# A change to a kernel

A Trainium2 kernel in Tile. Each change is traced through the code before it is run; then its result is given, and at the end why.

## The inputs

From the reference program:

~~~python
D_MODEL = 1024
BATCH = 1
SEQ = 512
DEPTH = 1
CTX_LEN = 256
GRID_W = 64
EPS = 1e-6
N_MOD = 9
D_FF = 2816
GLA_HEADS = 4
GLA_DK = D_MODEL // 8
GLA_DV = D_MODEL // 4
GLA_RANK = 16
GLA_TAU = 16.0
GLA_CHUNK = 64
DIFF_HEADS = 8
DIFF_DH = D_MODEL // 16
Q_BLOCK = 128
ROPE_BASE = 10000.0
GLA_QK = GLA_HEADS * GLA_DK
GLA_V = GLA_HEADS * GLA_DV
DIFF_QK = DIFF_HEADS * 2 * DIFF_DH
DIFF_V = DIFF_HEADS * 2 * DIFF_DH
IN_SPLITS = (GLA_QK, GLA_QK, GLA_V, GLA_V, 2 * GLA_RANK, DIFF_QK, DIFF_QK, DIFF_V, 2 * D_MODEL)
IN_COLS = 2 * GLA_QK + 2 * GLA_V + 2 * GLA_RANK + 2 * DIFF_QK + DIFF_V + 2 * D_MODEL
kernel_name = 'hybrid_gla_diffattn_macaron_dit'
_drawn_inputs = setup_inputs
def setup_inputs(seed: int = 0) -> dict:
    key = jax.random.key(seed)
    ks = jax.random.split(key, 30)
    f32 = jnp.float32
    def nrm(k, shape, scale):
        return jax.random.normal(k, shape, f32) * scale
    def gain(k, shape):
        return 1.0 + 0.02 * jax.random.normal(k, shape, f32)
    L = DEPTH
    return {
        'x': nrm(ks[0], (BATCH, SEQ, D_MODEL), 1.0),
        'c': nrm(ks[1], (BATCH, D_MODEL), 1.0),
        'ctx': nrm(ks[2], (BATCH, CTX_LEN, D_MODEL), 1.0),
        'c_ctx': nrm(ks[3], (D_MODEL,), 1.0),
        'w_ada': nrm(ks[4], (L, D_MODEL, N_MOD * D_MODEL), 0.5 * D_MODEL ** -0.5),
        'b_ada': nrm(ks[5], (L, N_MOD * D_MODEL), 0.02),
        'ffn1_norm': gain(ks[6], (L, D_MODEL)),
        'ffn1_w1': nrm(ks[7], (L, D_MODEL, D_FF), D_MODEL ** -0.5),
        'ffn1_w3': nrm(ks[8], (L, D_MODEL, D_FF), D_MODEL ** -0.5),
        'ffn1_w2': nrm(ks[9], (L, D_FF, D_MODEL), D_FF ** -0.5),
        'mix_norm': gain(ks[10], (L, D_MODEL)),
        'w_in': nrm(ks[11], (L, D_MODEL, IN_COLS), D_MODEL ** -0.5),
        'gla_gate_w2': nrm(ks[12], (L, 2, GLA_RANK, GLA_QK), GLA_RANK ** -0.5),
        'gla_gate_b': nrm(ks[13], (L, 2, GLA_QK), 0.1),
        'gla_out_norm': gain(ks[14], (L, GLA_V)),
        'diff_lambda': nrm(ks[15], (L, 4, DIFF_DH), 0.1),
        'diff_out_norm': gain(ks[16], (L, DIFF_V)),
        'w_branch_gla': nrm(ks[17], (L, GLA_V, D_MODEL), GLA_V ** -0.5),
        'w_branch_diff': nrm(ks[18], (L, DIFF_V, D_MODEL), DIFF_V ** -0.5),
        'w_out': nrm(ks[19], (L, D_MODEL, D_MODEL), D_MODEL ** -0.5),
        'ffn2_norm': gain(ks[20], (L, D_MODEL)),
        'ffn2_w1': nrm(ks[21], (L, D_MODEL, D_FF), D_MODEL ** -0.5),
        'ffn2_w3': nrm(ks[22], (L, D_MODEL, D_FF), D_MODEL ** -0.5),
        'ffn2_w2': nrm(ks[23], (L, D_FF, D_MODEL), D_FF ** -0.5),
        'final_norm': gain(ks[24], (D_MODEL,)),
    }
def setup_inputs(seed=0):
    import zlib
    import numpy as np
    out = dict(_drawn_inputs(seed))
    spreads = {}
    factors = {'ffn1_norm': 8.0,
     'mix_norm': 8.0,
     'gla_gate_w2': 2.75,
     'gla_gate_b': 8.0,
     'gla_out_norm': 25.507,
     'diff_lambda': 4.778,
     'diff_out_norm': 64.0,
     'ffn2_norm': 33.562,
     'final_norm': 8.032}
    for name, (base, spread) in spreads.items():
        noise = np.random.default_rng([zlib.crc32(name.encode()), seed]).standard_normal(out[name].shape)
        drawn = base * np.exp(spread * noise) if base else spread * noise
        out[name] = jnp.asarray(drawn.astype(out[name].dtype))
    for name, factor in factors.items():
        out[name] = (out[name] * factor).astype(out[name].dtype)
    return out
~~~

## The kernel

This version passes the check below. Parts that the changes do not touch are left out, as marked.

~~~python
import math
from contextlib import ExitStack
import numpy as np
import concourse.bass as bass
import concourse.tile as tile
from concourse import mybir
from concourse.masks import make_identity
F32 = mybir.dt.float32
F32R = mybir.dt.float32r
I32 = mybir.dt.int32
U8 = mybir.dt.uint8
AF = mybir.ActivationFunctionType
ALU = mybir.AluOpType
AX = mybir.AxisListType
PSUM = bass.MemoryType.PSUM
DRAM = bass.MemoryType.DRAM
P = 128
D = 1024
KT = D // P
TL = 512
TC = 256
T = TL + TC
# ... lines 23 to 28 stand in the diff
NL = 7
CK = 128
NCK = TL // CK
CW = CK + 1
PW = NCK * CW + TC + 1
C0 = NCK * CW
WPRI = 30
RB, WB = 2, 3
NH = 5
HN = TL // 2
HF = [(0, HN), (HN, HN)]
LAM_INIT = 0.8 - 0.6 * math.exp(-0.3 * 0)
V_BADA = 0
V_FFN1 = 72
V_MIX = 80
V_FFN2 = 88
V_FIN = 96
V_GLA = 104
V_DIFF = 112
V_GB = 120
VW = 128
def layer(tc, a, out, dump=None, stop=None):
    nc = tc.nc
    V, S, G, PE, SY = nc.vector, nc.scalar, nc.gpsimd, nc.tensor, nc.sync
    es = ExitStack()
    def pool(name, bufs=1, **kw):
        return es.enter_context(tc.tile_pool(name=name, bufs=bufs, **kw))
    cst = pool("cst")
    wp = pool("wp")
    hp = pool("hp")
    ps = pool("ps", space=PSUM)
    dr = pool("dr", space=DRAM)
    def big(nm):
        return ps.tile([P, 1024], F32, tag="big", name=nm, bufs=2)
    def sm(nm):
        return ps.tile([P, 512], F32, tag="sm", name=nm, bufs=2)
    def gm(nm):
        return ps.tile([P, 512], F32, tag="gm", name=nm, bufs=2)
    uid = [0]
    def u(s):
        uid[0] += 1
        return f"{s}{uid[0]}"
    def dbg(name, ap):
        if dump is not None and name in dump:
            SY.dma_start(dump[name], ap)
    ident = cst.tile([P, P], F32, name="ident")
    make_identity(nc, ident)
    ones = cst.tile([P, P], F32, name="ones")
    V.memset(ones, 1.0)
    vec = cst.tile([P, VW], F32, name="vec")
# ... lines 79 to 88 stand in the diff
        raw = wp.tile([P, 1024], F32, tag="raw", name=u("raw"), bufs=RB)
        hi = pl.tile([P, wt], F32R, tag="whi", name=u("whi"), bufs=n)
        lo = pl.tile([P, wt], F32R, tag="wlo", name=u("wlo"), bufs=n)
        with tc.high_priority(offset=WPRI):
            SY.dma_start(raw[:, :w], src)
            S.activation(hi[:, :w], raw[:, :w], AF.Copy)
            ld = (eng or V).tensor_tensor(lo[:, :w], raw[:, :w], hi[:, :w].bitcast(F32), op=ALU.subtract)
        loaded[0] = ld.ins
        return hi, lo
    def mm3(out_, wh, wl, xh, xlo, first, last):
# ... lines 99 to 109 stand in the diff
        for i in which:
            V.tensor_tensor(mods[:, m0 * 8:m1 * 8, i], mods[:, m0 * 8:m1 * 8, i],
                            vec[:, V_BADA + m0 * 8:V_BADA + m1 * 8], op=ALU.add)
# ... lines 113 to 118 stand in the diff
        V.tensor_scalar(y.bitcast(I32), y.bitcast(I32), -1, 0x5F3759DF, op0=ALU.mult, op1=ALU.add)
        for _ in range(3):
            V.scalar_tensor_tensor(t, y, -0.5, y, op0=ALU.mult, op1=ALU.mult)
            V.tensor_tensor(t, t, v, op=ALU.mult)
            V.scalar_tensor_tensor(y, t, 1.5, y, op0=ALU.add, op1=ALU.mult)
    class Rms:
        def __init__(self, pool_, n):
            self.p, self.n, self.c = pool_, n, 0
            self.acc = pool_.tile([P, n], F32, tag="acc", name=u("acc"), bufs=2)
        def square(self):
            self.c += 1
            if self.c == 1:
                return self.acc
            self.sq = self.p.tile([P, self.n], F32, tag="sq", name=u("sq"), bufs=2)
            return self.sq
        def add(self, ap, eng=V):
            sq = self.square()
            S.activation(sq, ap, AF.Square)
# ... lines 137 to 146 stand in the diff
        def scale(self, start=None):
            nt = self.n // P
            pv = sm(u("pv"))
            with tc.issue_after(start) if start else ExitStack():
                for t in range(nt):
                    for i, q in enumerate((self.acc, self.sq)):
                        PE.matmul(pv[:, t:t + 1], q[:, t * P:(t + 1) * P], ones[:, 0:1], start=i == 0, stop=i == 1)
            v = self.p.tile([P, nt], F32, tag="rv", name=u("v"), bufs=2)
            y = self.p.tile([P, nt], F32, tag="ry", name=u("y"), bufs=2)
            V.tensor_scalar(v, pv[:, :nt], 1.0 / D, EPS, op0=ALU.mult, op1=ALU.add)
            newton(self.p, y, v, [P, nt], "nw")
            return y
        def finish(self, R, start=None, after=None):
            if not callable(R):
                R = lambda t, R=R: R[:, t * P:(t + 1) * P]
            nt = self.n // P
            y = self.scale(start)
            with tc.issue_after(after()) if after else ExitStack():
                for t in range(nt):
                    dg = self.p.tile([P, P], F32, tag="dg", name=u("dg"), bufs=3)
                    V.tensor_scalar(dg, ident, y[:, t:t + 1], None, op0=ALU.mult)
                    mm = PE.matmul(R(t), ones, dg, start=True, stop=True)
            return mm.ins
    def mod_h(pool_, x_, R, k, m, i, ai, hh, hl):
        n = x_.shape[-1]
        h = pool_.tile([P, n], F32, tag="h", name=u("h"), bufs=2)
        sh = mods[:, m * 8 + k, i:i + 1]
        V.scalar_tensor_tensor(h, x_, modA[:, ai, k:k + 1], R, op0=ALU.mult, op1=ALU.mult)
        S.activation(hh, h, AF.Identity, bias=sh)
        V.scalar_tensor_tensor(hl, h, sh, hh.bitcast(F32), op0=ALU.add, op1=ALU.subtract)
    class Parts:
        def __init__(self, lat_, ctx=None):
            self.lat, self.ctx = lat_, ctx
        def at(self, i, k, o0, n):
            if o0 < TL:
                return self.lat[i][:, k, o0:o0 + n]
            return self.ctx[:, i, k, o0 - TL:o0 - TL + n]
    def lat_parts():
        return [hp.tile([P, KT, TL], F32R, tag=t, name=u(t)) for t in ("hH", "hL")]
    def new_h():
        return Parts(lat_parts(), hp.tile([P, 2, KT, TC], F32R, tag="hC", name=u("hC")))
    def mm_k(dst, w, h, k, segs):
        wh, wl = w
        ks = slice(k * P, (k + 1) * P)
        for o0, n in segs:
            PE.matmul(dst(o0, n), wl[:, ks], h.at(0, k, o0, n), start=(k == 0), stop=False)
        for i in (1, 0):
            for o0, n in segs:
                mm = PE.matmul(dst(o0, n), wh[:, ks], h.at(i, k, o0, n), start=False,
                               stop=(k == KT - 1 and i == 0))
        return mm.ins
    class Ffn:
        def __init__(self, w13, w2, h, segs):
            self.w13, self.w2, self.h, self.segs = w13, w2, h, segs
# ... lines 201 to 221 stand in the diff
                sl = slice(o0, o0 + n)
                S.activation(s[:, sl], pts[0][:, sl], AF.Silu)
            for o0, n in parts:
                sl = slice(o0, o0 + n)
                self.mark = V.tensor_tensor(g[:, sl], s[:, sl], pts[1][:, sl], op=ALU.mult).ins
                S.activation(gh[:, sl], g[:, sl], AF.Copy)
                V.tensor_tensor(gl[:, sl], g[:, sl], gh[:, sl].bitcast(F32), op=ALU.subtract)
            self.ring[f] = (gh, gl)
        def down_w(self, f0, nf, m, eng=None, hold=None):
            off = f0 * D + m * nf * P
            return wload(self.w2[:, off:off + nf * P], nf * P, eng, hold)
        def down(self, f0, nf, m, parts, w=None):
            wh, wl = w or self.down_w(f0, nf, m)
            for x_, o0, n, gt in parts:
                pt = gm(u("dn"))
                for j in range(nf):
                    ks = slice(j * P, (j + 1) * P)
                    gh, gl = self.ring[f0 + j]
                    mm3(pt[:, :n], wh[:, ks], wl[:, ks], gh[:, o0:o0 + n], gl[:, o0:o0 + n], j == 0, j == nf - 1)
                mm = V.scalar_tensor_tensor(x_, pt[:, :n], gt, x_, op0=ALU.mult, op1=ALU.add)
            return mm.ins
        def run(self, first, parts, extra=None):
            prev = None
            for f0, nf in CHUNKS:
                for j in range(nf):
                    if f0 + j >= first:
                        self.up(f0 + j)
                    mark = self.mark
                    if j == 0 and prev is not None:
                        for m in range(KT):
                            mark = self.down(*prev, m, parts(m))
                    if extra is not None:
                        with tc.issue_after(mark):
# ... lines 255 to 277 stand in the diff
        def ada_sum(k):
# ... lines 279 to 285 stand in the diff
                mm = PE.matmul(pa[g:g + 32, :256], scT[:, kk, :], aw[:, kk, :], start=kk < 4, stop=kk >= 4,
                               tile_position=(0, g))
            ars[k] = sp_.tile([P, 256], F32, tag="ar", name=u("ar"), bufs=3)
            S.activation(ars[k], pa[:, :256], AF.Copy)
            return mm.ins
        def ada_mods(k):
            pm = sm(u("pm"))
            for q in range(2):
                PE.transpose(pm[:, q * P:(q + 1) * P], ars[k][:, q * P:(q + 1) * P], ident)
            mt = sp_.tile([P, 2, 2], F32, tag="mt", name=u("mt"), bufs=3)
            V.tensor_reduce(mt, pm[:, :256].rearrange("p (q g i) -> p q i g", q=2, g=4)[:, :, 0:2, :], axis=AX.X,
                            op=ALU.add)
            for q in range(2):
                G.tensor_scalar(mods[:, 8 * q + k, :], mt[:, q, :],
                                vec[:, V_BADA + 8 * q + k:V_BADA + 8 * q + k + 1], None, op0=ALU.add)
            G.tensor_scalar(modA[:, 0:2, k], mods[:, 8 + k, :], 1.0, vec[:, V_FFN1 + k:V_FFN1 + k + 1],
                            op0=ALU.add, op1=ALU.mult)
        def ahead():
# ... lines 304 to 349 stand in the diff
    mod_scale(3, V_MIX, 4, 1)
    mod_scale(4, V_FFN2, 7, 0)
# ... lines 352 to 371 stand in the diff
    dbg("c1", xc)
    ffn_es.close()
    if stop == "ffn1":
        n2_es.close()
        xs1.close()
        es.close()
        return
    xsp = dr.tile([P, KT, TL], F32, name="xsp")
    SY.dma_start(xsp, xl)
    mgd = dr.tile([16, P, TL], F32, name="mgd")
    def gemm_lat(blks, eng=None):
        ws = [wload(a["win"][b], eng=eng) for b in blks]
        pts = [gm(u("pl")) for _ in blks]
        for k in range(KT):
            for w, pt in zip(ws, pts):
                mm_k(lambda o0, n: pt[:, o0:o0 + n], w, hx, k, [(0, TL)])
        return pts
    def mgate(pool_, tag, j, eng=None):
        pt, = gemm_lat([49 + j], eng)
        t = pool_.tile([P, TL], F32, tag=tag, name=u("mg"), bufs=2)
        S.activation(t, pt, AF.Tanh, scale=0.5)
        SY.dma_start(mgd[j], t)
    yp_es = ExitStack()
    ydp = yp_es.enter_context(tc.tile_pool(name="ydp", bufs=1))
    yD = ydp.tile([P, DH, TL], F32, tag="y0", name="yD")
    def gemm_fm(blk):
        w = wload(a["win"][blk])
        pl = gm(u("pl"))
        pc = sm(u("pc"))
        for k in range(KT):
            mm_k(lambda o0, n: pl if o0 == 0 else pc[:, :n], w, hx, k, [(0, TL), (TL, TC)])
        return pl, pc
    def tm_items(blk, nt, consume):
        w = []
        def item(t2):
            if not w:
                w.extend(wload(a["win"][blk + i]) for i in range(2))
            pt = gm(u("ptm"))
            for t in (t2, t2 + 1):
                o_ = pt[:, (t - t2) * 256:(t - t2 + 1) * 256]
                for k in range(KT):
                    wh, wl = w[k // 4]
                    cs = slice((k % 4) * 256, (k % 4 + 1) * 256)
                    f, l = k == 0, k == KT - 1
                    th, tl = [hx.at(q, k, t * P, P) for q in range(2)]
                    PE.matmul(o_, tl, wh[:, cs], start=f, stop=False)
                    PE.matmul(o_, th, wl[:, cs], start=False, stop=False)
                    PE.matmul(o_, th, wh[:, cs], start=False, stop=l)
            consume(t2, pt)
# ... lines 421 to 423 left out
        for _ in gen:
# ... lines 425 to 429 left out
    with tc.tile_pool(name="lmp", bufs=1) as lp:
# ... lines 431 to 439 left out
    with tc.tile_pool(name="dqp", bufs=1) as dq:
# ... lines 441 to 443 left out
        def rope(src, dst, scale):
# ... lines 445 to 449 left out
            dst = t1 if dst is None else dst
# ... lines 451 to 464 left out
        def diff_k(blk):
            pl, pc = gemm_fm(blk)
# ... lines 467 to 473 left out
            for c in range(2):
                r, o_ = slice(c * 64, (c + 1) * 64), slice((1 - c) * 64, (2 - c) * 64)
# ... lines 476 to 478 left out
        def diff_items(un, st):
# ... lines 480 to 484 left out
            def fv0():
                st["v"] = tuple(dp.tile([P, 6, 256], F32R, tag=t, name=u(t), bufs=2) for t in ("vh", "vl"))
# ... lines 487 to 495 left out
        def attend(un, st):
# ... lines 497 to 529 left out
            def value(i2):
                ah, al = aT[i2]
                hh, half = i2 // 2, i2 % 2
# ... lines 533 to 551 left out
        st = {}
        for hh, pl in enumerate(gemm_lat([0, 1], G)):
# ... lines 554 to 562 left out
        dp = df_es.enter_context(tc.tile_pool(name="dfp", bufs=1))
# ... lines 564 to 566 left out
        for un in range(1, 4):
# ... lines 568 to 582 left out
        for un in range(3):
# ... lines 584 to 599 left out
    gi = gc_es.enter_context(tc.tile_pool(name="gip", bufs=1))
# ... lines 601 to 609 left out
        pt = gm(u("pb"))
# ... lines 611 to 620 left out
    lp = lr_es.enter_context(tc.tile_pool(name="lrp", bufs=1, side="right"))
# ... lines 622 to 629 left out
    pl, pc = gemm_fm(48)
# ... lines 631 to 642 left out
        R = sm(u("Rd"))
# ... lines 644 to 683 left out
        st = {}
# ... lines 685 to 705 left out
    st, its = gla_items(0)
# ... lines 707 to 725 left out
    with tc.tile_pool(name="glp", bufs=1) as gp:
        IT = 1.0 / 16.0
        def gla_core(hd, st, tail):
# ... lines 729 to 813 left out
            def outs(hf):
# ... lines 815 to 817 left out
                ss = gp.tile([P, 2], F32, tag="ss", name=u("ss"), bufs=2)
                vv = gp.tile([P, 2], F32, tag="vv", name=u("vv"), bufs=2)
                rr = gp.tile([P, 2], F32, tag="rr", name=u("rr"), bufs=2)
                for c in range(2):
                    ch = 2 * hf + c
                    o_ = op[:, c, :]
# ... lines 824 to 834 left out
            def flips(hf):
# ... lines 836 to 842 left out
                for et in range(2):
                    S.activation(yG[:, 2 * hd + et, hs], tp[:, et * 256:(et + 1) * 256], AF.Copy,
                                 scale=gG[:, 2 * hd + et:2 * hd + et + 1])
# ... lines 846 to 867 left out
        for hd in range(GH):
# ... lines 869 to 884 left out
            st = nst
# ... lines 886 to 893 left out
    xp = xs2.enter_context(tc.tile_pool(name="xp2", bufs=1, side="right"))
    xl = xp.tile([P, KT, TL], F32, name="xl2")
# ... lines 896 to 898 left out
    with tc.tile_pool(name="brp", bufs=1, side="right") as bp:
# ... lines 900 to 908 left out
    hx = Parts(lat_parts())
    w0 = hp.tile([P, 2, 2, D], F32R, tag="hC", name="w0")
# ... lines 911 to 913 left out
    def w_out(h, m):
        o0, n = HF[h]
        sl = slice(o0, o0 + n)
        w = wo[m] if m < len(wo) else wload(a["wout"][m], eng=G if h and m % 2 else None)
        pt = gm(u("po"))
        for k in range(KT):
            mm = mm_k(lambda o_, n_: pt[:, :n_], w, Parts((zh, zl)), k, [(o0, n)])
# ... lines 921 to 924 left out
    def norm3(h, start, after):
        o0, n = HF[h]
        R = sm(u("R3"))
# ... lines 928 to 931 left out
    def up_half(f, h):
        w, _, ds = up2[f]
        for k in range(KT):
            for i in range(2):
                mm = mm_k(ds[i], w[i], f2.h, k, [HF[h]])
        return mm
    for m in range(KT):
        w_out(0, m)
        if m in (4, 6):
            i = m // 2 - 2
            raw = wp.tile([P, 1024], F32, tag="raw", name=u("raw"), bufs=RB)
# ... lines 943 to 952 left out
    if stop == "mix":
        xs2.close()
        es.close()
        return
    with tc.tile_pool(name="ffn2", bufs=1) as fp:
        f2.fp = fp
# ... lines 959 to 961 left out
        f2.run(2, lambda m: [(xl[:, m, :], 0, TL, gate[:, 3, m:m + 1])])
        out_f = out[0].rearrange("(p k t) -> p k t", p=P, k=KT)
        out_t = out[1].rearrange("(t p d) -> t p d", p=P, d=D)
        held = []
        xg = hp.tile([P, KT, TL], F32, tag="hH", name="xg")
        for o0, n in HF:
            sl = slice(o0, o0 + n)
            rf = Rms(n3, n)
            for m in range(KT):
                if o0 == 0:
                    held.append(f2.down_w(*CHUNKS[-1], m, hold=(fp, KT)))
                f2.down(*CHUNKS[-1], m, [(xl[:, m, sl], o0, n, gate[:, 3, m:m + 1])], held[m])
                rf.add(xl[:, m, sl])
                S.activation(xg[:, m, sl], xl[:, m, sl], AF.Copy, scale=vec[:, V_FIN + m:V_FIN + m + 1])
            if o0:
                tok = [big(u("tok")) for _ in range(n // P)]
                def flip(ks):
                    for k in ks:
                        for t, pt in enumerate(tok):
                            mm = PE.transpose(pt[:, k * P:(k + 1) * P], xg[:, k, o0 + t * P:o0 + (t + 1) * P], ident)
                    return mm.ins
                y = rf.scale(flip(range(4)))
                flip(range(4, KT))
                for t, pt in enumerate(tok):
                    for hs in (slice(0, D // 2), slice(D // 2, D)):
                        o = fp.tile([P, D // 2], F32, tag="ft", name=u("ft"), bufs=4)
                        if t % 2 == 0:
                            V.tensor_scalar(o, pt[:, hs], y[:, t:t + 1], None, op0=ALU.mult)
                        else:
                            S.activation(o, pt[:, hs], AF.Copy, scale=y[:, t:t + 1])
                        SY.dma_start(out_t[t][:, hs], o)
                break
            R = sm(u("Rf"))
            rf.finish(R)
            for k in range(0, KT, 2):
                o = fp.tile([P, 2, n], F32, tag="fo", name=u("fo"), bufs=4)
                V.tensor_tensor(o, xg[:, k:k + 2, sl], R[:, None, :n].to_broadcast([P, 2, n]), op=ALU.mult)
                SY.dma_start(out_f[:, k:k + 2], o)
    xs2.close()
# ... lines 1001 to 1016 stand in the diff
    r["ada01"] = g["w_ada"][0][:, :2 * D].reshape(KT, P, 2, KT, P).transpose(3, 1, 0, 2, 4).reshape(KT, P, KT, 256)
    r["ada"] = g["w_ada"][0][:, 2 * D:].T.reshape(56, P, D)
    gb = g["gla_gate_b"][0].reshape(8, P).T
    r["vecs"] = np.concatenate([_cols(g["b_ada"][0]), _cols(g["ffn1_norm"][0]), _cols(g["mix_norm"][0]),
                                _cols(g["ffn2_norm"][0]), _cols(g["final_norm"]), _cols(g["gla_out_norm"][0]),
# ... lines 1022 to 1028 stand in the diff
    def tm(wc):
        return wc.reshape(2, 4, P, 256).transpose(0, 2, 1, 3).reshape(2, P, D)
    blocks = []
    for i in range(4):
        s = slice(i * 256, (i + 1) * 256)
        blocks += [_fm(dq[:, s], 2), _fm(dk[:, s], 2), tm(dv[:, s])]
    for i in range(4):
        s, s2 = slice(i * P, (i + 1) * P), slice(i * 256, (i + 1) * 256)
        blocks += [_fm(gq[:, s], 1), _fm(gk[:, s], 1), tm(gv[:, s2]), tm(gg[:, s2])]
    blocks += [_fm(np.concatenate([lr] * 4, axis=1), 1), _fm(mg, 16)]
    r["win"] = np.concatenate(blocks, axis=0)
    r["wbr"] = np.concatenate([_fm(g["w_branch_gla"][0], 8), _fm(g["w_branch_diff"][0], 8)], axis=0)
    r["wout"] = _fm(g["w_out"][0], 8)
    w2 = g["gla_gate_w2"][0]
    st = np.zeros((4, 2, 16, 2, 512), np.float32)
    for d in range(2):
        st[:, d, :, d, :] = w2[d]
    r["gw2"] = st.reshape(P, 1024)
    r["dlam"] = g["diff_lambda"].reshape(1, 256)
    t = np.arange(TL)
    inv = np.float32(10000.0) ** (-np.arange(16, dtype=np.float32) / np.float32(16))
    ang = np.stack([(t // 64).astype(np.float32)[None, :] * inv[:, None],
                    (t % 64).astype(np.float32)[None, :] * inv[:, None]])
    co, si = np.cos(ang), np.sin(ang)
    cos = np.stack([co, co], axis=1).reshape(64, TL)
    sin = np.stack([-si, si], axis=1).reshape(64, TL)
    r["rope"] = np.stack([np.tile(cos, (2, 1)), np.tile(sin, (2, 1))], axis=1)
    i = np.arange(P)
    r["msk"] = np.stack([((i[:, None] // (2 * h) == i[None, :] // (2 * h)) &
                          (i[:, None] // h != i[None, :] // h)) for h in (64, 32, 16, 8, 4, 2, 1)],
                        axis=1).astype(np.float32)
    selb = np.zeros((8, 8, P), np.float32)
    selb[np.arange(8), np.arange(8), :] = 1.0
    r["selb"] = selb
    return {k: np.ascontiguousarray(v) for k, v in r.items()}
def kernel(**inputs):
    import concourse.bacc as bacc
    from concourse.bass_utils import run_bass_kernel_spmd
    arrays = arrange(inputs)
    nc = bacc.Bacc("TRN2", target_bir_lowering=False, num_devices=1)
    aps = {k: nc.dram_tensor(k, v.shape, mybir.dt.from_np(v.dtype), kind="ExternalInput").ap()
           for k, v in arrays.items()}
    out = nc.dram_tensor("out", (2, HN * D), F32, kind="ExternalOutput").ap()
# ... lines 1072 to 1075 left out
    return np.concatenate([o[0].reshape(P, KT, HN).transpose(2, 1, 0).reshape(HN, D), o[1].reshape(HN, D)], axis=0)[None]
~~~

## The check

Each version is built for the chip and then run in the instruction-level simulator with its race detector on. The run must end, and the outputs must be finite and agree with the reference within bounds. A version can fail by a data race, a semaphore race, a deadlock, NaN or inf, wrong values, a read of memory that it has not written, or a refusal by the build. The simulator fills memory that was never written with NaN and refuses most reads of bytes that still belong to an earlier tile. Tile gives a tile its slot at its first write; tiles of one tag take their slots in the order in which the code first writes them, while other ready work may be reordered; a deadlock over slots is found when the kernel is built. The race detector takes semaphore waits and drains, with what follows from them, as order. Queue order serves between TensorE's matmuls and transposes, except in the row-tile case below; on another engine it does not order a compute instruction's write after an earlier compute instruction's read, whatever the distance. It also counts as data races, when nothing orders them, two engines on one PSUM bank and 32-partition quadrant, reads included; two matmuls from different row tiles of one tiling mode into one bank and quadrant; and two Pool instructions in which different Q7 cores both read or both write the same 16 partitions, the cores being counted from each operand's start partition. A wait on an engine's compute instruction covers its earlier compute instructions. Most reads of SBUF or PSUM bytes last written under another tensor's name are refused, padding included.

## Change 1, to the kernel above

~~~diff
--- before.py
+++ after.py
@@ -23,6 +23,8 @@
 FF = 2816
 NF = FF // P
 CHUNKS = [(0, 6), (6, 6), (12, 5), (17, 5)]
+CHUNKS1 = [(f, 2) for f in range(0, 18, 2)] + [(18, 4)]
+TH, LH, CH = T // 2, TL // 2, TC // 2
 EPS = 1e-6
 GH = 4
 DH = 8
@@ -79,10 +81,6 @@
     SY.dma_start(vec, a["vecs"])
     mods = cst.tile([P, 72, 2], F32, name="mods")
     modA = cst.tile([P, 5, KT], F32, name="modA")
-    xs1 = ExitStack()
-    xp = xs1.enter_context(tc.tile_pool(name="xp", bufs=1, side="right"))
-    xl = xp.tile([P, KT, TL], F32, name="xl")
-    xc = xp.tile([P, KT, TC], F32, name="xc")
     loaded = [None]
     def wload(src, w=1024, eng=None, hold=None):
         pl, n, wt = (*hold, w) if hold else (wp, WB, 1024)
@@ -99,11 +97,11 @@
         PE.matmul(out_, wl, xh, start=first, stop=False)
         PE.matmul(out_, wh, xlo, start=False, stop=False)
         PE.matmul(out_, wh, xh, start=False, stop=last)
-    def ada_dot(pool_, sc, j, which):
-        w = pool_.tile([P, D], F32, tag="adaw", name=u("adaw"), bufs=4)
+    def ada_dot(pool_, junk, sc, j, which):
+        w = pool_.tile([P, D], F32, tag="adaw", name=u("adaw"), bufs=2)
         SY.dma_start(w, a["ada"][j - 16])
         for i in which:
-            jk = pool_.tile([P, D], F32, tag="adaj", name=u("adaj"), bufs=2)
+            jk = junk()
             V.scalar_tensor_tensor(jk, w, 1.0, sc[:, i, :], op0=ALU.mult, op1=ALU.mult,
                                    accum_out=mods[:, j, i:i + 1])
     def ada_bias(m0, m1, which):
@@ -113,6 +111,8 @@
     def mod_scale(dst, gv, m, i):
         V.scalar_tensor_tensor(modA[:, dst, :], mods[:, m * 8:m * 8 + 8, i], 1.0,
                                vec[:, gv:gv + KT], op0=ALU.add, op1=ALU.mult)
+    def halves(ap):
+        return ap.rearrange("p (t n) -> p t n", t=2)
     def newton(pool_, y, v, shp, tag):
         t = pool_.tile(shp, F32, tag=tag + "t", name=u("nt"))
         V.tensor_scalar(y.bitcast(I32), v.bitcast(I32), 1, None, op0=ALU.logical_shift_right)
@@ -137,10 +137,10 @@
             if 1 < self.c < KT:
                 eng.tensor_tensor(self.acc, self.acc, sq, op=ALU.add)
         def add2(self, ap, ap2):
-            n = ap.shape[-1]
+            n = TL
             sq = self.square()
-            S.activation(sq[:, :n], ap, AF.Square)
-            G.tensor_tensor(sq[:, n:], ap2, ap2, op=ALU.mult)
+            S.activation(halves(sq[:, :n]), ap, AF.Square)
+            G.tensor_tensor(halves(sq[:, n:]), ap2, ap2, op=ALU.mult)
             if 1 < self.c < KT:
                 for sl in (slice(0, n), slice(n, self.n)):
                     V.tensor_tensor(self.acc[:, sl], self.acc[:, sl], sq[:, sl], op=ALU.add)
@@ -201,21 +201,18 @@
             self.tot = sum(n for _, n in segs)
             self.ring = {}
         def psum(self):
-            if self.tot > TL:
-                t = [big(u("h13")) for _ in range(2)]
-                return t, [(lambda o0, n, q=q: q[:, o0:o0 + n]) for q in t]
             t = big(u("h13"))
             v = [t[:, :TL], t[:, TL:]]
             return v, [(lambda o0, n, q=q: q[:, o0:o0 + n]) for q in v]
         def up(self, f):
             pts, ds = self.psum()
             for i in range(2):
-                w = wload(self.w13[f, i], eng=G if f == 1 and self.tot > TL else None)
+                w = wload(self.w13[f, i])
                 for k in range(KT):
                     mm_k(ds[i], w, self.h, k, self.segs)
             self.act(f, pts)
         def act(self, f, pts):
-            fp, parts = self.fp, [(0, self.tot)] if f < NF - 1 else self.segs if self.tot > TL else HF
+            fp, parts = self.fp, [(0, self.tot)] if f < NF - 1 else HF
             s, g = [fp.tile([P, self.tot], F32, tag=t, name=u(t), bufs=2) for t in ("s", "g")]
             gh, gl = [fp.tile([P, self.tot], F32R, tag=t, name=u(t), bufs=8) for t in ("gh", "gl")]
             for o0, n in parts:
@@ -255,23 +252,36 @@
                             extra(f0 + j)
                 prev = (f0, nf)
     gate = cst.tile([P, 4, KT], F32, name="gate")
-    ada_es = ExitStack()
-    adp = ada_es.enter_context(tc.tile_pool(name="adp", bufs=1, side="right"))
-    sc = adp.tile([P, 2, D], F32, name="sc")
-    hx = new_h()
-    f1 = Ffn(a["f1w13"], a["f1w2"], hx, [(0, TL), (TL, TC)])
+    xs1, th_es, xt_es = ExitStack(), ExitStack(), ExitStack()
+    thp = th_es.enter_context(tc.tile_pool(name="thp", bufs=1, side="right"))
+    xT = xt_es.enter_context(tc.tile_pool(name="xtp", bufs=1, side="right")).tile([P, KT, 2, TH], F32, name="xT")
+    QN = 4 * TH
+    homes = [hp.tile([P, KT * TL], F32R, tag=t, name=u(t)) for t in ("hH", "hL", "hC")]
+    def quads(t):
+        return [t[:, i * QN:(i + 1) * QN].rearrange("p (k n) -> p k n", k=4) for i in range(2)]
+    B = {q: quads(t) for q, t in zip((0, 2, 3), homes)}
+    B[1] = [thp.tile([P, 4, TH], F32R, tag="s", name=u("b1"), bufs=2) for _ in range(2)]
+    spare = [t[:, 2 * QN:] for t in homes]
+    xs = dr.tile([P, KT, 2, TH], F32, name="xs")
+    w13 = a["f1w13"]
+    HT = [(0, TH), (TH, TH)]
+    h1 = Parts(B)
+    h1.at = lambda i, k, o0, n: B[k // 4 * 2 + o0 // TH][i][:, k % 4, :]
+    def psum2():
+        t = [big(u("h13")) for _ in range(2)]
+        return t, [(lambda o0, n, q=q: q[:, o0 // TH * 512:o0 // TH * 512 + TH]) for q in t]
     with tc.tile_pool(name="st", bufs=1) as sp_:
         scT = sp_.tile([P, KT, 32], F32, name="scT")
         V.memset(scT, 0.0)
         SY.dma_start(scT[:, :, 0:2], a["cT"])
         for k in range(0, KT, 2):
-            SY.dma_start(xl[:, k:k + 2, :], a["x"][:, k:k + 2, :])
-            SY.dma_start(xc[:, k:k + 2, :], a["ctx"][:, k:k + 2, :])
+            SY.dma_start(xT[:, k:k + 2], a["x"][:, k:k + 2])
         S.activation(scT[:, :, 0:2], scT[:, :, 0:2], AF.Silu)
+        xlat, xctx = xT[:, :, :, :LH], xT[:, :, :, LH:]
         r1 = Rms(sp_, T)
         for k in range(KT):
-            r1.add2(xl[:, k, :], xc[:, k, :])
-        pts, ds = f1.psum()
+            r1.add2(xlat[:, k], xctx[:, k])
+        pts, ds = psum2()
         ws = []
         R = gm(u("R")), gm(u("R"))
         ars = {}
@@ -279,7 +289,7 @@
             aw = sp_.tile([P, KT, 256], F32, tag="aw", name=u("aw"), bufs=5)
             SY.dma_start(aw, a["ada01"][k])
             if k == 0:
-                ws.extend(wload(f1.w13[0, i], eng=G) for i in range(2))
+                ws.extend(wload(w13[0, i], eng=G) for i in range(2))
             pa = sm(u("pa"))
             for kk in range(KT):
                 g = 32 * (kk % 4)
@@ -304,46 +314,212 @@
             ada_sum(0)
             ada_mods(0)
             return ada_sum(1)
+        def tok(k):
+            for i, (x_, R_) in enumerate(((xlat[:, k], R[0]), (xctx[:, k], R[1][:, :TC]))):
+                V.scalar_tensor_tensor(x_, x_, modA[:, i, k:k + 1], halves(R_), op0=ALU.mult, op1=ALU.mult)
+                S.activation(x_, x_, AF.Identity, bias=mods[:, k, i:i + 1])
+            for t in range(2):
+                hh, hl = (h1.at(i, k, t * TH, TH) for i in range(2))
+                S.activation(hh, xT[:, k, t], AF.Copy)
+                V.tensor_tensor(hl, xT[:, k, t], hh.bitcast(F32), op=ALU.subtract)
         with tc.issue_after(r1.finish(lambda t: R[t // 4][:, (t % 4) * P:(t % 4 + 1) * P], after=ahead)):
             ada_mods(1)
             mark = ada_sum(2)
         for k in range(KT):
-            mod_h(sp_, xl[:, k, :], R[0], k, 0, 0, 0, *[hx.at(q, k, 0, TL) for q in range(2)])
-            mod_h(sp_, xc[:, k, :], R[1][:, :TC], k, 0, 1, 1, *[hx.at(q, k, TL, TC) for q in range(2)])
+            tok(k)
             with tc.issue_after(mark):
                 for i in range(2):
-                    mark = mm_k(ds[i], ws[i], f1.h, k, f1.segs)
+                    mark = mm_k(ds[i], ws[i], h1, k, HT)
             if k + 2 < KT:
                 with tc.issue_after(mark):
                     ada_mods(k + 2)
                     if k + 3 < KT:
                         mark = ada_sum(k + 3)
+    ffn_es, sf_es = ExitStack(), ExitStack()
+    rg = ffn_es.enter_context(tc.tile_pool(name="ring", bufs=1))
+    sf = sf_es.enter_context(tc.tile_pool(name="sf", bufs=1))
+    def act_pair(f, pts):
+        gh, gl = ring[f]
+        s, p1, p3 = sums()[:, :T].rearrange("p (t n) -> p t n", t=2), *[q.rearrange("p (t n) -> p t n", t=2)[:, :, :TH] for q in pts]
+        S.activation(s, p1, AF.Silu)
+        V.tensor_tensor(s, s, p3, op=ALU.mult)
+        S.activation(gh, s, AF.Copy)
+        V.tensor_tensor(gl, s, gh.bitcast(F32), op=ALU.subtract)
+    def sums():
+        return sf.tile([P, D], F32, tag="Y", name=u("Y"), bufs=1)
+    ring = {}
+    def new_g(f):
+        ring[f] = tuple(rg.tile([P, 2, TH], F32R, tag=t, name=u(t), bufs=4) for t in ("gh", "gl"))
+    new_g(0)
+    act_pair(0, pts)
+    new_g(1)
+    pts, ds = psum2()
+    w1s = [wload(w13[1, i], eng=G) for i in range(2)]
+    q_ = [xT[:, 4 * (q // 2):4 * (q // 2) + 4, q % 2, :] for q in range(4)]
+    Tq = [[pl.tile([P, 4, TH], F32R, tag=f"T{q}", name=u("T")) for pl in (thp, sf)] for q in range(4)]
+    def split_q(i):
+        S.activation(Tq[i][0], q_[i], AF.Copy)
+        V.tensor_tensor(Tq[i][1], q_[i], Tq[i][0].bitcast(F32), op=ALU.subtract)
+    for i in range(2):
+        for k in range(KT):
+            mark = mm_k(ds[i], w1s[i], h1, k, HT)
+    V.tensor_tensor(q_[0], q_[0], q_[1], op=ALU.subtract)
+    V.tensor_tensor(q_[1], q_[3], q_[1], op=ALU.subtract)
+    V.scalar_tensor_tensor(q_[3], q_[0], -1.0, q_[3], op0=ALU.mult, op1=ALU.subtract)
+    split_q(0)
+    V.scalar_tensor_tensor(q_[2], q_[3], -1.0, q_[2], op0=ALU.mult, op1=ALU.subtract)
+    split_q(3)
+    split_q(1)
+    split_q(2)
+    act_pair(1, pts)
+    xt_es.close()
+    ada_es = ExitStack()
+    adp = ada_es.enter_context(tc.tile_pool(name="adp", bufs=1, side="right"))
+    sr = ada_es.enter_context(tc.tile_pool(name="sr", bufs=1, side="right"))
+    sc = adp.tile([P, 2, D], F32, name="sc")
     SY.dma_start(sc[:, 0, :], a["c"].to_broadcast([P, D]))
     SY.dma_start(sc[:, 1, :], a["c_ctx"].to_broadcast([P, D]))
     S.activation(sc, sc, AF.Silu)
     pairs, ones_ = list(range(16, 40)), list(range(40, 72))
-    def more_ada(f):
-        if f < 1:
-            return
-        n2, n1 = (2, 0) if f < 5 else (1, 2)
-        for q, n, w in ((pairs, n2, (0, 1)), (ones_, n1, (0,))):
-            for j in q[:n]:
-                ada_dot(adp, sc, j, w)
-                if j == 23:
-                    ada_bias(2, 3, (0, 1))
-                    for i in range(2):
-                        V.tensor_scalar(gate[:, i, :], mods[:, 16:24, i], 0.5, None, op0=ALU.mult)
-            del q[:n]
-    ffn_es = ExitStack()
-    f1.fp = ffn_es.enter_context(tc.tile_pool(name="ffn1", bufs=1))
-    f1.act(0, pts)
-    lat_part = lambda m: (xl[:, m, :], 0, TL, gate[:, 0, m:m + 1])
-    ctx_part = lambda m: (xc[:, m, :], TL, TC, gate[:, 1, m:m + 1])
-    f1.run(1, lambda m: [lat_part(m), ctx_part(m)], more_ada)
+    def more_ada():
+        if pairs:
+            for j in pairs[:2]:
+                ada_dot(adp, sums, sc, j, (0, 1))
+                if j < 24:
+                    G.tensor_scalar(mods[:, j, :], mods[:, j, :], vec[:, V_BADA + j:V_BADA + j + 1], None,
+                                    op0=ALU.add)
+                    G.tensor_scalar(gate[:, 0:2, j - 16], mods[:, j, :], 0.5, None, op0=ALU.mult)
+            del pairs[:2]
+        else:
+            for j in ones_[:4]:
+                ada_dot(adp, sums, sc, j, (0,))
+            del ones_[:4]
+    def split_w(raw, hi, lo):
+        S.activation(hi, raw, AF.Copy)
+        V.tensor_tensor(lo, raw, hi.bitcast(F32), op=ALU.subtract)
+        return hi, lo
+    def ring_w(raw):
+        return split_w(raw, *(wp.tile([P, 1024], F32R, tag=t, name=u(t), bufs=WB) for t in ("whi", "wlo")))
+    def prep(p, i):
+        X = wp.tile([P, 1024], F32, tag="raw", name=u("raw"), bufs=RB)
+        L = sf.tile([P, 1024], F32, tag="L", name=u("L"), bufs=1)
+        A = sf.tile([P, 512], F32, tag="A", name=u("A"), bufs=1)
+        Y = sums()
+        l, r = slice(0, 512), slice(512, 1024)
+        with tc.high_priority(offset=WPRI):
+            SY.dma_start(X[:, l], w13[2 * p, i][:, l])
+            SY.dma_start(A, w13[2 * p + 1, i][:, l])
+            SY.dma_start(L[:, r], w13[2 * p + 1, i][:, r])
+            SY.dma_start(L[:, l], w13[2 * p, i][:, r])
+            V.tensor_tensor(X[:, r], A, L[:, r], op=ALU.add)
+            V.tensor_tensor(Y[:, l], X[:, l], X[:, r], op=ALU.add)
+            V.tensor_tensor(Y[:, r], X[:, l], A, op=ALU.add)
+            V.tensor_tensor(A, Y[:, l], L[:, l], op=ALU.add)
+            return ring_w(X), ring_w(Y), L, A
+    def late(w):
+        with tc.high_priority(offset=WPRI):
+            return split_w(w[2], spare[1], spare[2]), split_w(w[3], spare[0][:, :512], spare[0][:, 512:])
+    def prod(dst, w, c0, op, first):
+        for k in range(4):
+            ks = slice(c0 + k * P, c0 + (k + 1) * P)
+            hi, lo = w[0][:, ks], w[1][:, ks]
+            bh, bl = op[0][:, k, :], op[1][:, k, :]
+            PE.matmul(dst, lo, bh, start=first and k == 0, stop=False, skip_group_check=True)
+            PE.matmul(dst, hi, bl, start=False, stop=False, skip_group_check=True)
+            mm = PE.matmul(dst, hi, bh, start=False, stop=k == 3, skip_group_check=True)
+        return mm.ins
+    ss = {}
+    def small(tag):
+        return sr.tile([P, TH], F32, tag=tag, name=u(tag), bufs=1)
+    def unit(p, i, w, fills, nxt):
+        t = big(u("st"))
+        pa, pf, pe = t[:, :TH], t[:, 512:512 + TH], sm(u("pe"))[:, :TH]
+        X, Y = w[0], w[1]
+        def out(q, c, neg, add=None, psum=None):
+            f, h = 2 * p + q // 2, q % 2
+            sq = s[:, q, :]
+            if i == 0:
+                if psum is None:
+                    V.tensor_tensor(sq, c, add, op=ALU.add)
+                return S.activation(sq, sq if psum is None else psum, AF.Silu, scale=-1.0 if neg else 1.0)
+            if psum is None:
+                V.tensor_tensor(c, c, add, op=ALU.add)
+            src = c if psum is None else psum
+            if neg:
+                V.scalar_tensor_tensor(sq, src, -1.0, sq, op0=ALU.mult, op1=ALU.mult)
+            else:
+                V.tensor_tensor(sq, sq, src, op=ALU.mult)
+            gh, gl = (g[:, h, :] for g in ring[f])
+            S.activation(gh, sq, AF.Copy)
+            V.tensor_tensor(gl, sq, gh.bitcast(F32), op=ALU.subtract)
+        if i == 0:
+            s = ss[p] = thp.tile([P, 4, TH], F32, tag="s", name=u("s"), bufs=2)
+            new_g(2 * p)
+            new_g(2 * p + 1)
+        s = ss[p]
+        L, S4 = late(w)
+        prod(pa, X, 0, B[0], True)
+        c1 = small("c1")
+        S.activation(c1, pa, AF.Copy)
+        prod(pf, X, 512, Tq[0], True)
+        prod(pa, Y, 0, Tq[3], False)
+        c2 = small("c2")
+        S.activation(c2, pa, AF.Copy)
+        for f in fills[:2]:
+            f()
+        if not fills:
+            prod(pe, L, 0, B[2], True)
+            out(0, c1, False, pe)
+        prod(pa, Y, 512, Tq[1], False)
+        c3 = small("c3")
+        S.activation(c3, pa, AF.Copy)
+        for f in fills[2:]:
+            f()
+        nw = prep(*nxt) if nxt else None
+        out(3, c3, True, pf)
+        more_ada()
+        prod(pa, L, 512, Tq[2], False)
+        out(2, None, True, psum=pa)
+        if fills:
+            prod(pe, L, 0, B[2], True)
+            out(0, c1, False, pe)
+        prod(pf, S4, 0, B[3], True)
+        out(1, c2, False, pf)
+        return nw
+    w2d = a["f1w2"]
+    def down_w(f0, nf, m, eng=None, hold=None):
+        off = f0 * D + m * nf * P
+        return wload(w2d[:, off:off + nf * P], nf * P, eng, hold)
+    LAT, CTX = (slice(0, LH), TL), (slice(LH, TH), TC)
+    def down(f0, nf, w, c0, seg):
+        (sl, n), (wh, wl) = seg, w
+        pt = gm(u("dn"))
+        o_ = halves(pt[:, :n])
+        for j in range(nf):
+            ks = slice(c0 + j * P, c0 + (j + 1) * P)
+            gh, gl = (g[:, :, sl] for g in ring[f0 + j])
+            mm3(o_, wh[:, ks], wl[:, ks], gh, gl, j == 0, j == nf - 1)
+        return o_
+    def down_add(p, m, wd):
+        if m % 4 == 0:
+            wd[0] = wload(w2d[:, 2 * p * D + m * 256:2 * p * D + (m + 4) * 256])
+        y = sr.tile([P, 2, TH], F32, tag="yd", name=u("yd"), bufs=2)
+        for i, seg in enumerate((LAT, CTX)):
+            S.activation(y[:, :, seg[0]], down(2 * p, 2, wd[0], m % 4 * 256, seg), AF.Copy, scale=gate[:, i, m:m + 1])
+        G.dma_start(xs[:, m], y, accum_op=ALU.add)
+    units = [(p, i) for p in range(1, NF // 2) for i in range(2)]
+    w = prep(*units[0])
+    SY.dma_start(xs, a["x"])
+    wd = [None]
+    for n, (p, i) in enumerate(units):
+        fills = [lambda m=4 * i + j: down_add(p - 1, m, wd) for j in range(4)] if p < NF // 2 - 1 else []
+        w = unit(p, i, w, fills, units[n + 1] if n + 1 < len(units) else None)
     assert not pairs and not ones_
     ada_bias(3, 5, (0, 1))
     ada_bias(5, 9, (0,))
     ada_es.close()
+    sf_es.close()
+    th_es.close()
     V.tensor_scalar(gate[:, 2, :], mods[:, 40:48, 0], 0.5, None, op0=ALU.mult)
     V.tensor_scalar(gate[:, 3, :], mods[:, 64:72, 0], 0.5, None, op0=ALU.mult)
     mod_scale(2, V_MIX, 4, 0)
@@ -352,20 +528,32 @@
     if dump is not None and "mods" in dump:
         V.memset(mods[:, 40:, 1], 0.0)
     dbg("mods", mods)
+    xp = xs1.enter_context(tc.tile_pool(name="xp", bufs=1, side="right"))
+    xl = xp.tile([P, KT, TL], F32, name="xl")
+    xc = xp.tile([P, KT, TC], F32, name="xc")
     n2_es = ExitStack()
     n2 = n2_es.enter_context(tc.tile_pool(name="n2", bufs=1, side="right"))
     rl, rc = Rms(n2, TL), Rms(n2, TC)
     dnw, held = ffn_es.enter_context(tc.tile_pool(name="dnw", bufs=1)), []
+    with tc.high_priority(offset=WPRI):
+        for m in range(KT):
+            SY.dma_start(halves(xl[:, m, :]), xs[:, m, :, :LH])
+        for m in range(KT):
+            SY.dma_start(halves(xc[:, m, :]), xs[:, m, :, LH:])
+    def down_last(w, seg, x_, gt):
+        o_ = down(*CHUNKS1[-1], w, 0, seg)
+        V.scalar_tensor_tensor(halves(x_), o_, gt, halves(x_), op0=ALU.mult, op1=ALU.add)
     for m in range(KT):
-        w = f1.down_w(*CHUNKS[-1], m, hold=(dnw, NH) if m < NH else None)
-        f1.down(*CHUNKS[-1], m, [lat_part(m)], w)
+        w = down_w(*CHUNKS1[-1], m, hold=(dnw, NH) if m < NH else None)
+        down_last(w, LAT, xl[:, m, :], gate[:, 0, m:m + 1])
         held += [w] * (m < NH)
         rl.add(xl[:, m, :])
     R2 = big(u("R"))
     rl.finish(R2)
     hx = new_h()
     for m in range(KT):
-        f1.down(*CHUNKS[-1], m, [ctx_part(m)], held[m] if m < NH else f1.down_w(*CHUNKS[-1], m, G))
+        w = held[m] if m < NH else down_w(*CHUNKS1[-1], m, G)
+        down_last(w, CTX, xc[:, m, :], gate[:, 1, m:m + 1])
         rc.add(xc[:, m, :], G)
         mod_h(n2, xl[:, m, :], R2[:, :TL], m, 3, 0, 2, *[hx.at(q, m, 0, TL) for q in range(2)])
     dbg("x1", xl)
@@ -1001,16 +1189,16 @@
     es.close()
 def _fm(w, n):
     return w.reshape(KT, P, n, P).transpose(2, 1, 0, 3).reshape(n, P, D)
-def _w2(w):
+def _w2(w, chunks):
     b = w.reshape(NF, P, KT, P)
-    return np.concatenate([b[f0:f0 + nf].transpose(1, 2, 0, 3).reshape(P, -1) for f0, nf in CHUNKS], axis=1)
+    return np.concatenate([b[f0:f0 + nf].transpose(1, 2, 0, 3).reshape(P, -1) for f0, nf in chunks], axis=1)
 def _cols(v):
     return v.reshape(-1, P).T
 def arrange(inp):
     g = {k: np.asarray(v) for k, v in inp.items()}
     r = {}
-    r["x"] = g["x"][0].T.reshape(KT, P, TL).transpose(1, 0, 2)
-    r["ctx"] = g["ctx"][0].T.reshape(KT, P, TC).transpose(1, 0, 2)
+    x, ctx = (v.T.reshape(KT, P, 2, -1).transpose(1, 0, 2, 3) for v in (g["x"][0], g["ctx"][0]))
+    r["x"] = np.concatenate([x, ctx], axis=3)
     r["c"] = g["c"].reshape(1, D)
     r["c_ctx"] = g["c_ctx"].reshape(1, D)
     r["cT"] = np.stack([g["c"][0].reshape(KT, P).T, g["c_ctx"].reshape(KT, P).T], axis=2)
@@ -1022,7 +1210,7 @@
                                 _cols(g["diff_out_norm"][0]), gb], axis=1)
     for n in "12":
         r[f"f{n}w13"] = np.stack([_fm(g[f"ffn{n}_w1"][0], NF), _fm(g[f"ffn{n}_w3"][0], NF)], axis=1)
-        r[f"f{n}w2"] = _w2(g[f"ffn{n}_w2"][0])
+        r[f"f{n}w2"] = _w2(g[f"ffn{n}_w2"][0], CHUNKS1 if n == "1" else CHUNKS)
     w = g["w_in"][0]
     gq, gk, gv, gg, lr, dq, dk, dv, mg = np.split(
         w, np.cumsum([512, 512, 1024, 1024, 32, 1024, 1024, 1024]).tolist(), axis=1)
~~~

### Trace

1. Hunks in order.
- Constants: `CHUNKS1` is nine pairs plus `(18, 4)`; `TH`=384, `LH`=256, `CH`=128.
- The `xp` pool moves from the top to after the unit loop of the first FFN.
- `ada_dot` takes `junk`; tag `adaw` goes from 4 buffers to 2.
- `halves` is added, and `add2` uses it.
- `Ffn.psum/up/act` lose the T-wide case.
- Setup: `xT`, `homes` (tags hH, hL, hC), `B`, `spare`, DRAM `xs`, `psum2`. `tok(k)` replaces `mod_h`.
- Main part: `act_pair`, the `Tq` sums, `more_ada`, `prep`, `late`, `prod`, `unit`, `down_add` and the unit loop.
- Tail: `xl`/`xc` are read back from `xs`, and `down_last` runs on chunk (18, 4).
- Host: `_w2` takes chunks; `x` and `ctx` are merged.

2. Home sizes. Each home has KT*TL = 4096 columns and QN = 1536, so two quads take 3072 and `spare` has 1024. `late` writes 1024 columns into `spare[1]` and `spare[2]`, and twice 512 into `spare[0]`. `hC` was [2, 8, 256] = 4096 columns. The sizes fit.

3. PSUM. `psum2` puts token half 0 at columns 0..383 and half 1 at 512..895, two banks. In `unit`, `pa` is bank 0 and `pf` bank 1 of `t`; `pe` is an `sm` bank. Only one accumulation is open per bank. ScalarE copies `pa` while PE writes `pf`, a different bank. The hardware allows reads of `pa` in mid-accumulation when synchronised, and Tile supplies the waits.

4. Weight slots, WB = 3. `prep` takes two whi/wlo pairs (X, Y), and `down_add` at m%4==0 takes the third. `prep(*nxt)` follows the last use of X (`prod(pf, X, 512, ...)`), of Y (`prod(pa, Y, 512, ...)`) and of `wd[0]` (`fills[2:]`). `L` and `A` have one buffer each, and `late(w)` reads them at the unit's start, before the next `prep` writes. No cycle appears.

5. Slots of `s` and the ring. Tag `s` has two buffers, taken by `B[1]`. `B[1]` is last read by the f=1 matmuls, before `ss[1]` is written. The ring has 4 slots: 0,1 are held by pair 0 and 2,3 by pair 1. Pair 2 needs pair 0's slots, whose `down` runs during p=1. This closes, and it also fixes that pair 0 is projected down in p=1.

6. Do the products give W·h? Let A11, A12 be block 2p's k halves and A21, A22 block 2p+1's. X = [A11, A21+A22]; Y = [A11+A21+A22, A11+A21]; `A` ends as A11+A12+A21+A22. T0 = B11−B12; T1 = B22−B12; T3 = B12−B11−B22; T2 = B11−B12+B22−B21.
- c1 = A11·B11, and c1+pe adds A12·B21: output 0 is right.
- c3 reduces to −A21·B11 + A22(B12−B11−B22). Adding pf = (A21+A22)(B11−B12) and negating gives A21·B12+A22·B22: output 3 is right.
- c3 + A22·T2, negated, gives A21·B11+A22·B21: output 2 is right.

7. Output 1 is `out(1, c2, False, pf)`. c2 + S4·B22 = A11·B12 + A12·B22 + (A21+A22)(B12−B11). The last term would cancel only against the old `pf`. But the line is `prod(pf, S4, 0, B[3], True)`, and `start=first and k == 0` begins a new group. By the Trainium skill's PSUM page, such a matmul clears the bits of the bank and overwrites, so the old `pf` is lost. No line adds it to c2: `out(3, ...)` adds it to `c3` or `sq` only. Every even block from 2 to 20 is wrong for token half 1 by a term as large as the result. This is certain if the run gets that far.

8. Count of `more_ada`. There are 20 units (p = 1..10, i = 0, 1). `pairs` has 24 entries, two a call: 12 calls. `ones_` has 32, four a call: 8 calls. The total is 20, so the assert holds and every call lies inside a unit.

9. Who writes `gate[:, 0:2, ...]`? The tile is `gate = cst.tile([P, 4, KT], ...)` with no memset. Columns 0:2 are written only by `G.tensor_scalar(gate[:, 0:2, j - 16], ...)` in `more_ada`. The removed `V.tensor_scalar(gate[:, i, :], mods[:, 16:24, i], 0.5, ...)` had run once j reached 23, ahead of the first `down`.

10. Unit 0 by hand, (p, i) = (1, 0). The fills are m = 0..3 of `down_add(0, m, wd)`. `for f in fills[:2]: f()` runs m=0,1 and `fills[2:]` runs m=2,3. Each issues `S.activation(y..., scale=gate[:, i, m:m + 1])`. Only afterwards comes `more_ada()`, for j = 16, 17, writing gate columns 0 and 1. Unit 1 reads m = 4..7, then writes columns 2 and 3. Columns 4..7 are written in units 2 and 3. So all eight pair-0 reads precede their writes in the code.

11. Could an earlier write save step 10? The ada01 path fills `mods[:, 8*q + k]` for q = 0, 1, that is blocks 0..15, and `modA`; it never touches `gate`. The writes of `gate[:, 2, :]` and `gate[:, 3, :]` are other bytes and later still. No call of `more_ada` stands between its definition and the loop. Reordering cannot help: Tile takes the traced order, so the later write must wait for the earlier read. In unit 0 the whole `gate` tile has had no write at all. The suspicion stands.

12. Middle trip: unit 2, p=2, reads gate 0..3, already written. Only pair 0 is affected. Its bad `y` goes by `G.dma_start(xs[:, m], y, accum_op=ALU.add)` into every row of `xs`, so the damage reaches all tokens.

13. Remaining places. The accumulating DMA is issued from GpSimd, as SWDGE requires; the earlier fill of `xs` and the repeated adds are same-tile accesses that Tile orders. The down output `halves(pt[:, :512])` fits one bank. Tail reads of `xs` follow all adds. `down_last` covers f 18..21, which are the four live ring slots.

14. Two faults remain. Output 1 gives finite wrong values, found only by comparison. The gate read comes in the first unit, on every schedule, from bytes nobody has written, and is met first. It may show as a refused read or as NaN from the fill; its nature is a read of unwritten memory. The forecast is a failure by that read, with wrong values behind it.

Verdict before the run: it reads memory that it has not written, or goes out of bounds (chance of passing: 2 in 100).

### Result

The version read memory that it had not written, or went out of bounds.

~~~text
RuntimeError: Attempt to read data for sbuf tensor gate_80 (id: 11) accessed memory that's uninitialized
~~~

## Trying a fix

Steps 9 and 10 found this: the message's `gate_80` is `gate`, whose unwritten bytes `down_add` reads in unit 0. Three `more_ada` calls before the loop, with unit 0's own, supply columns 0 to 7 in time. Step 7's slip at `pf` is mended too.

~~~diff
--- before.py
+++ after.py
@@ -484,5 +484,5 @@
             prod(pe, L, 0, B[2], True)
             out(0, c1, False, pe)
-        prod(pf, S4, 0, B[3], True)
+        prod(pf, S4, 0, B[3], False)
         out(1, c2, False, pf)
         return nw
@@ -512,4 +512,6 @@
     SY.dma_start(xs, a["x"])
     wd = [None]
+    for _ in range(3):
+        more_ada()
     for n, (p, i) in enumerate(units):
         fills = [lambda m=4 * i + j: down_add(p - 1, m, wd) for j in range(4)] if p < NF // 2 - 1 else []
~~~

Columns 0 to 5 are written before unit 0 and 6 and 7 within it, ahead of unit 1's reads. The 23 calls exceed the 20 needed; later ones find empty lists and the assert holds. The accumulated `pf` cancels the extra term of output 1. The new junk tiles share tag `Y` in code order without a cycle. The remaining risk is rounding in the combined products, or a race that the early stop hid. Chance of passing: 77 in 100.

The patched version passed the check.

The pass confirms the two edits together; the patched version was not run on a chip. The patch cures the fault: every column of `gate` that `down_add` reads now has an earlier write. It gives up some spreading: three `more_ada` rounds run ahead of the loop, and the last three units have none. Two extra calls before unit 0's fills and one before unit 1's would also do. The `pf` hunk was not tested alone.

## Why change 1 failed

The deciding rule is that an activation may not read its `scale` from bytes without a write. It comes from the message; the order comes from the code. Before the change, the bulk write of both gate rows came once j reached 23, at f=4, and the first `down` came at f=6.

A chip would be harmed too: ScalarE would scale by whatever those bytes hold, and the sum goes into `xs`.

The second fault's rule is `first_mm` on the Trainium skill's PSUM page: a new group overwrites a sum still needed. No run shows it alone.

The trace in hindsight. Steps 9 to 11 decided it, by the true cause.

Step 12 is false where it says "Only pair 0 is affected". Unit 3 (p=2, i=1) reads columns 4..7 before its own `more_ada()` writes 6 and 7, so pair 1 is affected at m=6,7.

Step 5 is false where it says that the ring "fixes that pair 0 is projected down in p=1". Pair 2's first ring write comes in unit 3 (i=1), since a tile takes its slot at its first write. The ring would allow pair 0's `down` in unit 2 as well.

The algebra of steps 6 and 7 holds when recomputed, and the repaired line agrees with it, though the failing run stopped before showing it. The pass of the patched version also settles step 4's slot question. No step rested on left-out lines.

To carry over. When a change replaces one bulk write of a per-column scale by column-wise writes interleaved with the work, list for each loop trip the columns read and the columns written so far, starting at the first trip. Where products share a PSUM bank, check each `start` flag against the algebra that needs the earlier sum.
